# A change to a kernel

A Trainium2 kernel in Tile for eight cores. Each change is traced through the code before it is run; then its result is given, and at the end why.

## The inputs

From the reference program:

~~~python
D_MODEL = 1024
BATCH = 1
SEQ = 1024
DEPTH = 1
GRID_W = 64
CTX_LEN = 256
EPS = 1e-6
N_MOD = 6
D_RNN = 1024
RG_BLOCKS = 8
RG_BLOCK = D_RNN // RG_BLOCKS
CONV_W = 4
CONV_PAD_L = 2
RG_C = 8.0
MLA_HEADS = 8
QK_NOPE = 64
QK_ROPE = 32
V_HEAD = 64
Q_LORA = 256
KV_LORA = 128
ROPE_BASE = 10000.0
ATTN_SCALE = (QK_NOPE + QK_ROPE) ** -0.5
Q_BLOCK = 128
N_BRANCH = 2
N_EXPERTS = 16
CAPACITY_FACTOR = 2
D_EXPERT = 1024
SPLIT_POINTS = (D_RNN, 2 * D_RNN, 2 * D_RNN + Q_LORA, 2 * D_RNN + Q_LORA + KV_LORA, 2 * D_RNN + Q_LORA + KV_LORA + QK_ROPE)
D_IN = 2 * D_RNN + Q_LORA + KV_LORA + QK_ROPE + N_BRANCH * D_MODEL
kernel_name = "hybrid_rglru_mla_ecmoe_diffusion_layer"
~~~

The reference program's inputs, by name, type and shape, before any split over the cores:

~~~text
x: bfloat16 [1, 1024, 1024]
c: bfloat16 [1, 1024]
ctx: bfloat16 [1, 256, 1024]
c_ctx: bfloat16 [1024]
w_ada: bfloat16 [1, 1024, 6144]
b_ada: bfloat16 [1, 6144]
g_norm1: bfloat16 [1, 1024]
g_norm2: bfloat16 [1, 1024]
w_in: bfloat16 [1, 1024, 4512]
conv_w: bfloat16 [1, 4, 1024]
conv_b: bfloat16 [1, 1024]
rg_wa: bfloat16 [1, 2, 8, 128, 128]
rg_ba: bfloat16 [1, 2, 1024]
rg_wx: bfloat16 [1, 2, 8, 128, 128]
rg_bx: bfloat16 [1, 2, 1024]
rg_lambda: bfloat16 [1, 2, 1024]
w_rnn_out: bfloat16 [1, 1024, 1024]
g_q_lora: bfloat16 [1, 256]
w_uq: bfloat16 [1, 256, 768]
g_kv_lora: bfloat16 [1, 128]
w_uk: bfloat16 [1, 128, 512]
w_uv: bfloat16 [1, 128, 512]
g_q_nope: bfloat16 [1, 64]
g_q_rope: bfloat16 [1, 32]
g_k_nope: bfloat16 [1, 64]
g_k_rope: bfloat16 [1, 32]
w_mla_out: bfloat16 [1, 512, 1024]
w_o: bfloat16 [1, 1024, 1024]
w_router: bfloat16 [1, 1024, 16]
w_e_gate: bfloat16 [1, 16, 1024, 1024]
w_e_up: bfloat16 [1, 16, 1024, 1024]
w_e_down: bfloat16 [1, 16, 1024, 1024]
~~~

## The kernel

This version passes the check below. Parts that the changes do not touch are left out, as marked.

~~~python
import numpy as np
from concourse import mybir
import concourse.bass as bass
import concourse.kernels.custom_comms.mesh as mesh
AF = mybir.ActivationFunctionType
ALU = mybir.AluOpType
AX = mybir.AxisListType
BF = mybir.dt.bfloat16
F16 = mybir.dt.float16
F32 = mybir.dt.float32
U32 = mybir.dt.uint32
RG = [list(range(8))]
A8 = ("core_a", "core_b", "hbm")
SCALE = 96.0 ** -0.5
EPS = 1e-6
def input_shard_spec():
    return {
        "x": (None, A8, None),
        "ctx": (None, A8, None),
        "w_ada": (None, None, A8),
        "b_ada": (None, A8),
        "w_uq": (None, None, A8),
# ... lines 23 to 36 left out
    }
def _rope_tables():
    t = np.arange(1024)
    row = (t // 64).astype(np.float64)
    col = (t % 64).astype(np.float64)
    inv = 10000.0 ** (-np.arange(8, dtype=np.float64) / 8)
    ang = np.concatenate([row[:, None] * inv, col[:, None] * inv], axis=1)
    return np.concatenate([np.cos(ang), np.sin(ang)], axis=1).astype(np.float32)
def kernel(tc, ins, outs):
    nc = tc.nc
    out = outs[0]
    V, S, P, T = nc.vector, nc.scalar, nc.gpsimd, nc.tensor
    def gather(o, i, pat="R p f -> S p R f"):
        mesh.tile_mesh_einops_device(tc, o, i, repeat=pat, replica_groups=RG)
    def a2a(o, i, pat="R p S f -> S p R f"):
        mesh.tile_mesh_einops_device(tc, o, i, rearrange=pat, replica_groups=RG)
    tri = (np.arange(128)[None, :] > np.arange(128)[:, None]).astype(np.float32) * np.float32(1e-30)
    cst_np = np.concatenate([np.eye(128, dtype=np.float32), tri, np.tile(np.arange(128, dtype=np.float32), (128, 1))], axis=1)
    cst_d = nc.inline_tensor(cst_np, name="const_tab")
    rope_d = nc.inline_tensor(_rope_tables(), name="rope_tab")
    pid = nc.sync.partition_id()
    SYNC = mybir.DependencyInfo(mybir.DependencyClass.Sync, mybir.DependencyReason.DATA)
# ... lines 59 to 62 left out
    ):
        def pa(dt=F32, name="pa"):
            return PS.tile([128, 512 if dt == F32 else 1024], dt, name=name, tag="a", bufs=5)
        def ps3(name="sps"):
            return PS.tile([128, 3, 512], F32, name=name, tag="S", bufs=1)
        def dma(o, i, eng=None, after=None):
            ins_ = (eng or nc.sync).dma_start(out=o, in_=i)
            if after is not None:
                tc.add_manual_dep(ins_.ins, after.ins.name, SYNC, reason="bandwidth")
            return ins_
        tc.keep_in_program_order(S.preload_act_table_set("natural_log_exp_and_others"))
        E_cm = tc.sbuf_pool(name="early", bufs=1)
        E = E_cm.__enter__()
        xo = C.tile([128, 1024], BF, name="xo")
        dma(xo[:], ins["x"][0, :, :], S)
        cc = E.tile([128, 2, 8], BF, name="cc")
        dma(cc[:, 0, :], ins["c"][0, :].rearrange("(p k) -> p k", k=8))
        dma(cc[:, 1, :], ins["c_ctx"][:].rearrange("(p k) -> p k", k=8))
        cst = C.tile([128, 384], F32, name="cst")
        dma(cst[:], cst_d[:, :])
        idf, tri, iot = cst[:, 0:128], cst[:, 128:256], cst[:, 256:384]
        wad = M.tile([128, 8, 768], BF, name="wad", tag="B4")
        w_ada = ins["w_ada"][0, :, :].rearrange("(p k) n -> p k n", k=8)
        for q in range(2):
            dma(wad[:, 4 * q:4 * q + 4, :], w_ada[:, 4 * q:4 * q + 4, :])
        co = E.tile([32, 1024], BF, name="co", tag="gl")
        dma(co[:], ins["ctx"][0, :, :], S)
        vrow = E.tile([32, 128], BF, name="vrow")
        V.memset(vrow[:], 0.0)
        vrowb = E.tile([32, 128], BF, name="vrowb", tag="krs")
        V.memset(vrowb[:], 0.0)
        dma(vrow[0:6, :], ins["b_ada"][0, :].rearrange("(v n) -> v n", n=128), S)
        dma(vrow[6:14, :], ins["g_norm1"][0, :].rearrange("(v n) -> v n", n=128), S)
        dma(vrow[14:22, :], ins["g_norm2"][0, :].rearrange("(v n) -> v n", n=128), S)
        dma(vrowb[0:4, :], ins["conv_w"][0, :, :], P)
        dma(vrowb[4:5, :], ins["conv_b"][0:1, :], P)
        dma(vrowb[5:7, :], ins["rg_ba"][0, :, :], P)
        dma(vrowb[7:9, :], ins["rg_bx"][0, :, :], P)
        dma(vrowb[9:11, :], ins["rg_lambda"][0, :, :], P)
        dma(vrowb[11:13, :], ins["g_q_lora"][0, :].rearrange("(a n) -> a n", a=2), P)
        dma(vrowb[13:14, :], ins["g_kv_lora"][0:1, :], P)
        dma(vrowb[14:15, 0:64], ins["g_q_nope"][0:1, :], P)
        dma(vrowb[15:16, 0:64], ins["g_k_nope"][0:1, :], P)
        gkr = E.tile([128, 32], BF, name="gkr")
        dma(gkr[:], ins["g_k_rope"][0:1, :].to_broadcast([128, 32]), P)
        gqr = E.tile([128, 32], BF, name="gqr")
        dma(gqr[:], ins["g_q_rope"][0:1, :].to_broadcast([128, 32]), P)
        w_in = ins["w_in"][0, :, :].rearrange("(k p) n -> p k n", p=128)
        w416 = E.tile([128, 8, 416], BF, name="w416", tag="F4")
        dma(w416[:], w_in[:, :, 2048:2464])
        win = E.tile([128, 4, 8, 128], BF, name="win")
        dma(win[:, 0], w_in[:, :, bass.ds(pid * 128, 128)])
        idb = C.tile([128, 128], BF, name="idb")
        V.tensor_copy(idb[:], idf)
        idh = C.tile([128, 128], F16, name="idh")
        V.tensor_copy(idh[:], idf)
        iot16 = C.tile([128, 128], F16, name="iot16")
        V.tensor_copy(iot16[:], iot)
        one1 = C.tile([128, 2], F16, name="one1")
        V.memset(one1[:], 1.0)
        epsc = C.tile([128, 1], F32, name="epsc")
        V.memset(epsc[:], EPS)
        def rstd(o, ss, n):
            np_ = ss.shape[0]
            S.activation(o, ss, AF.Ln, scale=1.0 / n, bias=epsc[0:np_, :])
            S.activation(o, o, AF.Exp, scale=-0.5)
        junk = E.tile([128, 1024], F16, name="junk", tag="H1")
        ss1 = E.tile([128, 1], F32, name="ss1")
        S.activation(junk[:], xo[:], AF.Square, accum_out=ss1[:])
        rs1 = E.tile([128, 1], F32, name="rs1")
        rstd(rs1[:], ss1[:], 1024)
        xn = E.tile([128, 1024], F32, name="xn", tag="F2")
        V.tensor_scalar_mul(xn[:], xo[:], rs1[:])
        se = E.tile([128, 2, 8], F32, name="se")
        S.activation(se[:], cc[:], AF.Exp, scale=-1.0)
        V.tensor_scalar_add(se[:], se[:], 1.0)
        sr = E.tile([128, 2, 8], F32, name="sr")
        V.reciprocal(sr[:], se[:])
        V.tensor_mul(se[:], sr[:], cc[:])
        sil = E.tile([128, 8, 4], F16, name="sil")
# ... lines 143 to 145 left out
        ss2 = E.tile([32, 1], F32, name="ss2")
        S.activation(junk[0:32, :], co[:], AF.Square, accum_out=ss2[:])
        rs2 = E.tile([32, 1], F32, name="rs2")
        rstd(rs2[:], ss2[:], 1024)
        cn = E.tile([32, 1024], F32, name="cn", tag="F3")
        V.tensor_scalar_mul(cn[:], co[:], rs2[:])
        pm = pa()
        for j in range(6):
            for k in range(8):
                T.matmul(pm[:, 4 * j:4 * j + 4], wad[:, k, 128 * j:128 * j + 128], sil[:, k, :], start=k == 0, stop=k == 7)
        pv = pa(BF)
        vT = C.tile([128, 54], F32, name="vT")
        T.transpose(pv[:, 0:32], vrow[:, :], idb[0:32, 0:32])
        V.tensor_copy(vT[:, 0:22], pv[:, 0:22])
        pms = E.tile([128, 6, 4], F32, name="pms")
        V.tensor_copy(pms[:], pm[:, 0:24].rearrange("p (v j) -> p v j", v=6))
        msend = E.tile([128, 6, 2], F32, name="msend")
        pmv = pms[:].rearrange("p v (j h) -> p v j h", h=2)
        V.tensor_add(msend[:], pmv[:, :, :, 0], pmv[:, :, :, 1])
        t_mod = V.tensor_add(msend[:], msend[:], vT[:, 0:6].unsqueeze(2).to_broadcast([128, 6, 2]))
        T.transpose(pv[:, 32:64], vrowb[:, :], idb[0:32, 0:32])
        V.tensor_copy(vT[:, 22:54], pv[:, 32:64])
        mods = C.tile([128, 8, 6, 2], F32, name="mods")
        gather(mods[:].rearrange("p r j l -> p r (j l)"), msend[:].rearrange("p j l -> p (j l)"))
        rope_o = E.tile([128, 32], F32, name="rope_o")
        dma(rope_o[:], rope_d[bass.ds(pid * 128, 128), :], after=t_mod)
        rope_a = E.tile([128, 8, 32], F32, name="rope_a")
        dma(rope_a[:], rope_d[:, :].rearrange("(r p) j -> p r j", p=128), after=t_mod)
        wuq = E.tile([128, 2, 96], BF, name="wuq")
        dma(wuq[:], ins["w_uq"][0, :, :].rearrange("(a p) n -> p a n", p=128), after=t_mod)
        wukv = E.tile([128, 128], BF, name="wukv")
        dma(wukv[:, 0:64], ins["w_uk"][0, :, :], after=t_mod)
        dma(wukv[:, 64:128], ins["w_uv"][0, :, :], after=t_mod)
        wg = E.tile([128, 4, 128], BF, name="wg")
        dma(wg[:, 0:2, :], ins["rg_wa"][0, :, 0, :, :].rearrange("d i j -> i d j"), after=t_mod)
        dma(wg[:, 2:4, :], ins["rg_wx"][0, :, 0, :, :].rearrange("d i j -> i d j"), after=t_mod)
        for i, off in ((1, 1024), (2, 2464), (3, 3488)):
            dma(win[:, i], w_in[:, :, bass.ds(pid * 128 + off, 128)], after=t_mod)
        mv = mods[:].rearrange("p r j l -> p (r j) l").rearrange("p (v k) l -> p v k l", v=6)
        modA = C.tile([128, 8, 2], F32, name="modA")
        V.scalar_tensor_tensor(modA[:], mv[:, 1], 1.0, vT[:, 6:14].unsqueeze(2).to_broadcast([128, 8, 2]), op0=ALU.add, op1=ALU.mult)
        G2 = C.tile([128, 8], F32, name="G2")
        V.scalar_tensor_tensor(G2[:], mv[:, 4, :, 0], 1.0, vT[:, 14:22], op0=ALU.add, op1=ALU.mult)
        hT = E.tile([128, 8, 160], F32, name="hT", tag="F1")
        hhi = E.tile([128, 8, 160], F16, name="hhi", tag="H2")
        hlo = E.tile([128, 8, 160], F16, name="hlo", tag="H3")
        pc = pa()
        for k in range(8):
            T.transpose(pc[:, 32 * k:32 * k + 32], cn[:, 128 * k:128 * k + 128], idf[0:32, 0:32])
        xall = M.tile([128, 8, 8, 160], F16, name="xall", tag="B3")
        for g in range(2):
            px = pa()
            for k in range(4):
                T.transpose(px[:, 128 * k:128 * k + 128], xn[:, 128 * (4 * g + k):128 * (4 * g + k) + 128], idf)
            for k in range(4):
                kk = 4 * g + k
                V.tensor_scalar(hT[:, kk, 0:128], px[:, 128 * k:128 * k + 128], modA[:, kk, 0:1], mv[:, 0, kk, 0:1], op0=ALU.mult, op1=ALU.add)
                S.activation(hT[:, kk, 128:160], pc[:, 32 * kk:32 * kk + 32], AF.Identity, scale=modA[:, kk, 1:2], bias=mv[:, 0, kk, 1:2])
            sl = slice(4 * g, 4 * g + 4)
            V.tensor_copy(hhi[:, sl], hT[:, sl])
            V.tensor_sub(hlo[:, sl], hT[:, sl], hhi[:, sl])
        gather(xall[:].rearrange("p r k t -> p r (k t)"), hhi[:].rearrange("p k t -> p (k t)"))
        pz = pa()
        pzc = pa()
        for g in range(2):
            for i, hh in enumerate((hhi, hlo)):
                for k in range(4 * g, 4 * g + 4):
                    T.matmul(pz[:, 0:416], hh[:, k, 0:128], w416[:, k, :], start=g == 0 and i == 0 and k == 0, stop=g == 1 and i == 1 and k == 7)
        for g in range(2):
            for i, hh in enumerate((hhi, hlo)):
                for k in range(4 * g, 4 * g + 4):
                    T.matmul(pzc[0:32, 0:160], hh[:, k, 128:160], w416[:, k, 256:416], start=g == 0 and i == 0 and k == 0, stop=g == 1 and i == 1 and k == 7)
        zo = E.tile([128, 416], F32, name="zo")
        zc = E.tile([32, 160], F32, name="zc")
        sq = E.tile([128, 3], F32, name="sq")
        sqc = E.tile([32, 2], F32, name="sqc")
        S.activation(junk[:, 0:256], pz[:, 0:256], AF.Square, scale=256 ** -0.5, accum_out=sq[:, 0:1])
        V.tensor_copy(zo[:], pz[:, 0:416])
        S.activation(junk[:, 256:384], pz[:, 256:384], AF.Square, scale=128 ** -0.5, accum_out=sq[:, 1:2])
        S.activation(junk[:, 384:416], pz[:, 384:416], AF.Square, scale=32 ** -0.5, accum_out=sq[:, 2:3])
        rq = E.tile([128, 3], F32, name="rq")
        rstd(rq[:], sq[:], 1.0)
        V.tensor_copy(zc[:], pzc[0:32, 0:160])
        S.activation(junk[0:32, 512:640], pzc[0:32, 0:128], AF.Square, scale=128 ** -0.5, accum_out=sqc[:, 0:1])
        S.activation(junk[0:32, 640:672], pzc[0:32, 128:160], AF.Square, scale=32 ** -0.5, accum_out=sqc[:, 1:2])
        rqc = E.tile([32, 2], F32, name="rqc")
        rstd(rqc[:], sqc[:], 1.0)
        V.tensor_scalar_mul(zo[:, 0:256], zo[:, 0:256], rq[:, 0:1])
        V.tensor_scalar_mul(zo[:, 256:384], zo[:, 256:384], rq[:, 1:2])
        V.scalar_tensor_tensor(zo[:, 384:416], zo[:, 384:416], rq[:, 2:3], gkr[:], op0=ALU.mult, op1=ALU.mult)
        krr = E.tile([128, 32], F32, name="krr")
        rt = E.tile([128, 4, 16], F32, name="rt")
        P.tensor_mul(rt[:, 0, :], zo[:, 384:400], rope_o[:, 0:16])
        P.tensor_mul(rt[:, 1, :], zo[:, 400:416], rope_o[:, 16:32])
        P.tensor_mul(rt[:, 2, :], zo[:, 384:400], rope_o[:, 16:32])
        P.tensor_mul(rt[:, 3, :], zo[:, 400:416], rope_o[:, 0:16])
        P.tensor_sub(krr[:, 0:16], rt[:, 0, :], rt[:, 1, :])
        P.tensor_add(krr[:, 16:32], rt[:, 2, :], rt[:, 3, :])
        V.tensor_scalar_mul(zc[:, 0:128], zc[:, 0:128], rqc[:, 0:1])
        V.scalar_tensor_tensor(zc[:, 128:160], zc[:, 128:160], rqc[:, 1:2], gkr[0:32, :], op0=ALU.mult, op1=ALU.mult)
        pt1 = pa()
        for a in range(2):
            T.transpose(pt1[:, 128 * a:128 * a + 128], zo[:, 128 * a:128 * a + 128], idf)
        T.transpose(pt1[:, 256:384], zo[:, 256:384], idf)
        T.transpose(pt1[:, 384:416], zc[:, 0:128], idf[0:32, 0:32])
        pt2 = pa()
        T.transpose(pt2[0:32, 0:128], krr[:], idf)
        T.transpose(pt2[0:32, 128:160], zc[:, 128:160], idf[0:32, 0:32])
        cs = E.tile([128, 832], F16, name="cs")
        krs = E.tile([32, 320], F16, name="krs", tag="krs")
        for a in range(2):
            S.activation(cs[:, 128 * a:128 * a + 128], pt1[:, 128 * a:128 * a + 128], AF.Copy, scale=vT[:, 33 + a:34 + a])
            V.scalar_tensor_tensor(cs[:, 256 + 128 * a:384 + 128 * a], pt1[:, 128 * a:128 * a + 128], vT[:, 33 + a:34 + a], cs[:, 128 * a:128 * a + 128], op0=ALU.mult, op1=ALU.subtract)
        S.activation(cs[:, 512:672], pt1[:, 256:416], AF.Copy, scale=vT[:, 35:36])
        V.scalar_tensor_tensor(cs[:, 672:832], pt1[:, 256:416], vT[:, 35:36], cs[:, 512:672], op0=ALU.mult, op1=ALU.subtract)
        call = M.tile([128, 8, 832], F16, name="call", tag="B4")
        gather(call[:], cs[:])
        S.copy(krs[:, 0:160], pt2[0:32, 0:160])
        V.tensor_sub(krs[:, 160:320], pt2[0:32, 0:160], krs[:, 0:160])
        kra = E.tile([96, 8, 320], F16, name="kra", tag="F3")
        gather(kra[64:96, :, :], krs[:, :])
        zr = E.tile([128, 1286], F16, name="zr", tag="H2")
        for a, b in ((0, 2), (1026, 1029), (1285, 1286)):
            V.memset(zr[:, a:b], 0.0)
        for h in range(2):
            p = pa()
            for k in range(8):
                mm = T.matmul(p[:], win[:, 0, k, :], xall[:, 4 * h:4 * h + 4, k, 0:128], start=k == 0, stop=k == 7)
            t_z = mm
            S.copy(zr[:, 2 + 512 * h:514 + 512 * h], p[:])
        p = pa()
        for k in range(8):
            T.matmul(p[:, 0:256], win[:, 0, k, :], xall[:, :, k, 128:160], start=k == 0, stop=k == 7)
        S.copy(zr[:, 1029:1285], p[:, 0:256])
        wrnn = E.tile([128, 8, 128], BF, name="wrnn")
        dma(wrnn[:], ins["w_rnn_out"][0, :, :].rearrange("(r p) n -> p r n", p=128), after=t_z)
        wmla = E.tile([64, 8, 128], BF, name="wmla")
        dma(wmla[:], ins["w_mla_out"][0, :, :].rearrange("(r d) n -> d r n", d=64), after=t_z)
        wrt = C.tile([128, 8, 16], BF, name="wrt")
        dma(wrt[:], ins["w_router"][0, :, :].rearrange("(k p) e -> p k e", p=128), after=t_z)
        dg = E.tile([128, 4, 128], BF, name="dg")
        for k in range(4):
            V.tensor_scalar_mul(dg[:, k, :], idb[:], vT[:, 22 + k:23 + k])
        xc = E.tile([128, 1280], F16, name="xc", tag="H1")
        SEG = ((0, 512, 0), (512, 512, 512), (1024, 256, 1027))
        for o0, ln, b0 in SEG:
            p = pa()
            for k in range(4):
                T.matmul(p[:, 0:ln], dg[:, k, :], zr[:, b0 + k:b0 + k + ln], start=k == 0, stop=k == 3)
            V.tensor_scalar_add(xc[:, o0:o0 + ln], p[:, 0:ln], vT[:, 26:27])
        gl = E.tile([128, 1024], F16, name="gl", tag="gl")
        tg = E.tile([128, 2, 1024], F16, name="tg")
        for h in range(2):
            p = pa()
            for k in range(8):
                T.matmul(p[:], win[:, 1, k, :], xall[:, 4 * h:4 * h + 4, k, 0:128], start=k == 0, stop=k == 7)
            S.activation(gl[:, 512 * h:512 * h + 512], p[:], AF.Gelu_apprx_tanh)
        hb = E.tile([128, 4], F32, name="hb")
        V.tensor_scalar_mul(hb[:, 0:4], vT[:, 27:31], 0.5)
        tt = E.tile([128, 2, 1280], F16, name="tt", tag="F5")
        av = [E.tile([128, 1280], F32, name=f"a{d}", tag=("F1", "F2")[d]) for d in range(2)]
        for g in range(4):
            for o0, ln, b0 in SEG:
                p = pa()
                T.matmul(p[:, 0:ln], wg[:, g, :], xc[:, o0:o0 + ln], start=True, stop=True)
                dst = av[g][:, o0:o0 + ln] if g < 2 else tt[:, g - 2, o0:o0 + ln]
                S.activation(dst, p[:, 0:ln], AF.Tanh, scale=0.5, bias=hb[:, g:g + 1])
        for w in range(2):
            for h in range(2):
                p = pa()
                for k in range(8):
                    T.matmul(p[:], win[:, 2 + w, k, :], xall[:, 4 * h:4 * h + 4, k, 0:128], start=k == 0, stop=k == 7)
                S.activation(tg[:, w, 512 * h:512 * h + 512], p[:], AF.Tanh, scale=0.5)
        sp = E.tile([128, 6], F32, name="sp")
        V.tensor_scalar(sp[:, 2:4], vT[:, 31:33], -1.0, 0.0, op0=ALU.mult, op1=ALU.max)
        V.scalar_tensor_tensor(sp[:, 0:2], sp[:, 2:4], 2.0, vT[:, 31:33], op0=ALU.mult, op1=ALU.add)
        S.activation(sp[:, 0:2], sp[:, 0:2], AF.Exp, scale=-1.0)
        S.activation(sp[:, 0:2], sp[:, 0:2], AF.Ln, bias=1.0)
        V.tensor_add(sp[:, 4:6], sp[:, 0:2], sp[:, 2:4])
        sc4 = E.tile([128, 2], F32, name="sc4")
        V.tensor_scalar_mul(sc4[:], sp[:, 4:6], -4.0)
        lnhalf = E.tile([128, 2], F32, name="lnhalf")
        V.memset(lnhalf[:, 0:1], float(np.log(0.5)))
        V.memset(lnhalf[:, 1:2], float(np.float32(1.0) + np.float32(2.0 ** -23)))
        KTh = E.tile([97, 1280], F16, name="KTh")
        KTl = E.tile([96, 1280], F16, name="KTl")
        P.memset(KTh[96:97, :], 1.0)
        for dst, c0 in ((KTh, 0), (KTl, 160)):
            P.tensor_copy(dst[64:96, 0:1024].rearrange("p (r t) -> p r t", r=8), kra[64:96, :, c0:c0 + 128])
            P.tensor_copy(dst[64:96, 1024:1280].rearrange("p (r t) -> p r t", r=8), kra[64:96, :, c0 + 128:c0 + 160])
        ckc = E.tile([128, 2, 8, 32], F16, name="ckc")
        for lo in range(2):
            V.tensor_copy(ckc[:, lo], call[:, :, 640 + 160 * lo:672 + 160 * lo])
        vaug = E.tile([128, 10, 128], F16, name="vaug")
        P.memset(vaug[:, :, 64:128], 1.0)
        qt = M.tile([128, 4096], F32, name="qt", tag="B6")
# ... lines 342 to 347 left out
        r4 = qt[:, 1408:1920].rearrange("p (i r d) -> p i r d", i=4, r=8)
        for i, (tb, gg) in enumerate(((0, 0), (1, 1), (1, 0), (0, 1))):
            P.tensor_mul(ra[:, i], rope_a[:, :, 16 * tb:16 * tb + 16], gqr[:, 16 * gg:16 * gg + 16].unsqueeze(1).to_broadcast([128, 8, 16]))
        gcol = E.tile([128, 2], F32, name="gcol")
        V.memset(gcol[:, 0:1], SCALE)
        V.tensor_scalar_mul(gcol[0:64, 0:1], vT[0:64, 36:37], SCALE)
        for g in range(2):
            p = pa()
            for r in range(4):
                for j, (c0, a) in enumerate(((0, 0), (128, 1), (256, 0), (384, 1))):
                    t_q = T.matmul(p[:, 96 * r:96 * r + 96], call[:, 4 * g + r, c0:c0 + 128], wuq[:, a, :], start=j == 0, stop=j == 3)
            pr4 = p[:, 0:384].rearrange("p (r d) -> p r d", r=4)
            V.tensor_copy(qs[:, 4 * g:4 * g + 4, :], pr4)
            S.activation(sqq[:, 4 * g:4 * g + 4, :], pr4, AF.Square)
        wo = M.tile([128, 8, 1024], BF, name="wo", tag="B0")
        wo_src = ins["w_o"][0, :, :].rearrange("(r p) n -> p r n", p=128)
        for q in range(4):
            dma(wo[:, 2 * q:2 * q + 2, :], wo_src[:, 2 * q:2 * q + 2, :], after=t_q)
        wex = {}
        def load_expert(nm, e, tag, after=None):
            t = M.tile([128, 8, 1024], BF, name=f"we_{nm}{e}", tag=tag)
            src = ins["w_e_" + nm][0, e, :, :].rearrange("(k p) n -> p k n", p=128)
            for q in range(4):
                dma(t[:, 2 * q:2 * q + 2, :], src[:, 2 * q:2 * q + 2, :], after=after)
            wex[nm, e] = t
        load_expert("gate", 0, "B1", t_q)
        load_expert("up", 0, "B2", t_q)
        def kt(tile_, j, np_):
            return tile_[0:np_, 128 * j:128 * j + 128]
        def ck(j, lo):
            b0 = 672 if lo else 512
            if j < 8:
                return call[:, j, b0:b0 + 128]
            return ckc[:, lo, 4 * (j - 8):4 * (j - 8) + 4, :].rearrange("p r t -> p (r t)")
# ... lines 382 to 390 left out
        st = E.tile([128, 26], F32, name="st")
        rst = E.tile([128, 26], F32, name="rst")
        V.tensor_reduce(st[:, 0:8], sqq[:, :, 0:64], axis=AX.X, op=ALU.add)
        V.tensor_reduce(st[:, 8:16], sqq[:, :, 64:96], axis=AX.X, op=ALU.add)
        V.tensor_scalar_mul(st[:, 8:16], st[:, 8:16], 2.0)
        V.tensor_reduce(st[:, 16:26], sqk[:], axis=AX.X, op=ALU.add)
        rstd(rst[:], st[:], 64)
        V.tensor_mul(qn[:, :, 0:64], qs[:, :, 0:64], rst[:, 0:8].unsqueeze(2).to_broadcast([128, 8, 64]))
        P.tensor_mul(qs[:, :, 64:96], qs[:, :, 64:96], rst[:, 8:16].unsqueeze(2).to_broadcast([128, 8, 32]))
        V.tensor_mul(kn[:], kn[:], rst[:, 16:26].unsqueeze(2).to_broadcast([128, 10, 64]))
        x1 = qs[:, :, 64:80]
        x2 = qs[:, :, 80:96]
# ... lines 403 to 408 left out
        QTh = E.tile([97, 1024], F16, name="QTh")
        QTl = E.tile([96, 1024], F16, name="QTl")
        for g, (j0, nj) in enumerate(((0, 4), (4, 4), (8, 2))):
            p = pa()
            for j in range(nj):
                T.transpose(p[0:64, 128 * j:128 * j + 128], kn[:, j0 + j, :], idf)
            o1, o2 = KTh[0:64, 128 * j0:128 * (j0 + nj)], KTl[0:64, 128 * j0:128 * (j0 + nj)]
            pi = p[0:64, 0:128 * nj]
            S.activation(o1, pi, AF.Copy, scale=vT[0:64, 37:38])
            V.scalar_tensor_tensor(o2, pi, vT[0:64, 37:38], o1, op0=ALU.mult, op1=ALU.subtract)
        for g in range(2):
            p = pa()
            for r in range(4):
                T.transpose(p[0:96, 128 * r:128 * r + 128], qn[:, 4 * g + r, :], idf)
            sl = slice(512 * g, 512 * g + 512)
            S.activation(QTh[0:96, sl], p[0:96, :], AF.Copy, scale=gcol[0:96, 0:1])
            V.scalar_tensor_tensor(QTl[:, sl], p[0:96, :], gcol[0:96, 0:1], QTh[0:96, sl], op0=ALU.mult, op1=ALU.subtract)
        bv = []
        for d in range(2):
            a = av[d]
            S.activation(a[:], a[:], AF.Exp, scale=sc4[:, d:d + 1], bias=sc4[:, d:d + 1])
            b = E.tile([128, 1280], F32, name=f"b{d}", tag=("F3", "F4")[d])
            P.tensor_mul(b[:], a[:], a[:])
            S.activation(b[:], b[:], AF.Ln, scale=-1.0, bias=lnhalf[:, 1:2])
            S.activation(b[:], b[:], AF.Exp, scale=0.5, bias=lnhalf[:, 0:1])
            V.scalar_tensor_tensor(tt[:, d, :], tt[:, d, :], 1.0, xc[:], op0=ALU.add, op1=ALU.mult)
            P.tensor_mul(b[:], tt[:, d, :], b[:])
            bv.append(b)
            if d == 0:
                V.tensor_tensor_scan(b[:, 1024:1280], a[:, 1024:1280], b[:, 1024:1280], 0.0, op0=ALU.mult, op1=ALU.add)
                V.tensor_tensor_scan(b[:, 0:1024], a[:, 0:1024], b[:, 0:1024], b[:, 1279:1280], op0=ALU.mult, op1=ALU.add)
            else:
                V.tensor_tensor_scan(b[:, 1024:1280][:, ::-1], a[:, 1024:1280][:, ::-1], b[:, 1024:1280][:, ::-1], 0.0, op0=ALU.mult, op1=ALU.add)
                V.tensor_tensor_scan(b[:, 0:1024][:, ::-1], a[:, 0:1024][:, ::-1], b[:, 0:1024][:, ::-1], b[:, 1024:1025], op0=ALU.mult, op1=ALU.add)
        P.tensor_add(bv[0][:, 0:1024], bv[0][:, 0:1024], bv[1][:, 0:1024])
        rnn = E.tile([128, 1024], F16, name="rnn", tag="H2")
        V.tensor_mul(rnn[:], bv[0][:, 0:1024], gl[:])
        rnall = M.tile([128, 8, 1024], F16, name="rnall", tag="B3")
        gather(rnall[:], rnn[:])
        atall = M.tile([64, 8, 1024], F16, name="atall", tag="B4")
        mer = E.tile([128, 1024], F16, name="mer", tag="H1")
        mall = C.tile([128, 8, 128], F16, name="mall")
        for h in range(2):
            nm = E.tile([128, 4, 97], F32, name="nm", tag="H3")
            P.memset(nm[:], 0.0)
            for r in range(4):
                b = 4 * h + r
                sps = ps3()
                for i, (k0, kl) in enumerate(((0, 512), (512, 512), (1024, 256))):
                    T.matmul(sps[:, i, 0:kl], QTh[0:96, 128 * b:128 * b + 128], KTh[0:96, k0:k0 + kl], start=True, stop=True)
                V.tensor_reduce(nm[:, r, 96:97], sps[:].rearrange("p i k -> p (i k)")[:, 0:1280], axis=AX.X, op=ALU.max)
            p = pa()
            for r in range(4):
                T.transpose(p[0:97, 128 * r:128 * r + 128], nm[:, r, :], idf)
            V.tensor_scalar_mul(QTh[96:97, 512 * h:512 * h + 512], p[96:97, :], -1.0)
        aos = []
        for h in range(2):
            sl = slice(512 * h, 512 * h + 512)
            o = pa(name="o_acc")
            for j in range(10):
                p = pa()
                T.matmul(p[:], kt(KTh, j, 97), QTh[:, sl], start=True, stop=False)
                T.matmul(p[:], kt(KTh, j, 96), QTl[:, sl], start=False, stop=False)
                T.matmul(p[:], kt(KTl, j, 96), QTh[0:96, sl], start=False, stop=True)
                pr = E.tile([128, 512], F16, name="pr", bufs=4)
                S.activation(pr[:], p[:], AF.Exp)
                T.matmul(o[:], vaug[:, j, :], pr[:], start=j == 0, stop=j == 9)
            lg = E.tile([64, 512], F32, name="lg", tag="F1")
            S.activation(lg[:], o[64:128, :], AF.Ln)
            S.activation(lg[:], lg[:], AF.Exp, scale=-1.0)
            ao = E.tile([64, 512], F16, name="ao", bufs=2)
            V.tensor_mul(ao[:], o[0:64, :], lg[:])
            gather(atall[:, :, sl], ao[:])
        pmA = E.tile([128, 1024], F32, name="pmA", tag="F5")
        for h in range(2):
            sl = slice(512 * h, 512 * h + 512)
            p = pa()
            for r in range(8):
                t_r = T.matmul(p[:], wrnn[:, r, :], rnall[:, r, sl], start=r == 0, stop=r == 7)
            V.scalar_tensor_tensor(pmA[:, sl], tg[:, 0, sl], 1.0, p[:], op0=ALU.add, op1=ALU.mult)
        load_expert("down", 0, "B5", t_r)
        load_expert("gate", 1, "B6", t_r)
        load_expert("up", 1, "B3", t_r)
        for h in range(2):
            sl = slice(512 * h, 512 * h + 512)
            p = pa()
            for r in range(8):
                T.matmul(p[:], wmla[:, r, :], atall[:, r, sl], start=r == 0, stop=r == 7)
            t2 = E.tile([128, 512], F32, name="t2", tag="F2")
            V.scalar_tensor_tensor(t2[:], tg[:, 1, sl], 1.0, p[:], op0=ALU.add, op1=ALU.mult)
            V.tensor_add(mer[:, sl], t2[:], pmA[:, sl])
        a2a(mall[:], mer[:].rearrange("p (s t) -> p s t", s=8))
        mb = C.tile([128, 2, 1024], F16, name="mb")
        for i, v in ((0, 2), (1, 5)):
            for g in range(2):
                p = pa()
                for k in range(4):
                    T.transpose(p[:, 128 * k:128 * k + 128], mv[:, v, 4 * g + k, 0:1].to_broadcast([128, 128]), idf)
                S.activation(mb[:, i, 512 * g:512 * g + 512], p[:], AF.Copy, scale=0.5 if i == 0 else 1.0)
        E_cm.__exit__(None, None, None)
        L_cm = tc.sbuf_pool(name="late", bufs=1)
        L = L_cm.__enter__()
        wr32 = L.tile([128, 8, 16], F32, name="wr32")
        V.tensor_copy(wr32[:], wrt[:])
        gw = L.tile([128, 8, 16], F32, name="gw")
        V.tensor_mul(gw[:], wr32[:], G2[:].unsqueeze(2).to_broadcast([128, 8, 16]))
        pl = pa()
        for k in range(8):
            T.matmul(pl[:, 0:16], mv[:, 3, k, 0:1].to_broadcast([128, 128]), wr32[:, k, :], start=k == 0, stop=k == 7)
        lc = L.tile([128, 16], F32, name="lc")
        V.tensor_copy(lc[:], pl[:, 0:16])
        xw = L.tile([128, 1024], F32, name="xw")
        ssp = L.tile([128, 2], F32, name="ssp")
        junk3 = L.tile([128, 1024], F16, name="junk3")
        xwT = L.tile([128, 8, 128], F32, name="xwT")
# ... lines 524 to 536 left out
        ss3 = L.tile([128, 1], F32, name="ss3")
        V.tensor_add(ss3[:], ssp[:, 0:1], ssp[:, 1:2])
        rs3 = L.tile([128, 1], F32, name="rs3")
        rstd(rs3[:], ss3[:], 1024)
        xn2 = L.tile([128, 1024], F16, name="xn2")
# ... lines 542 to 545 left out
        lgt = L.tile([128, 16], F32, name="lgt")
        V.scalar_tensor_tensor(lgt[:], pl[:, 0:16], rs3[:], lc[:], op0=ALU.mult, op1=ALU.add)
        mx = L.tile([128, 1], F32, name="mx")
        V.tensor_reduce(mx[:], lgt[:], axis=AX.X, op=ALU.max, negate=True)
        sm = L.tile([128, 1], F32, name="sm")
        S.activation(lgt[:], lgt[:], AF.Exp, bias=mx[:], accum_out=sm[:])
        V.reciprocal(sm[:], sm[:])
        aff = L.tile([128, 8, 2], F32, name="aff")
        V.tensor_scalar_mul(aff[:].rearrange("p s e -> p (s e)"), lgt[:], sm[:])
        afa = L.tile([128, 8, 2], F32, name="afa")
        a2a(afa[:], aff[:])
        h2a = M.tile([128, 8, 1024], F16, name="h2a", tag="B4")
        gather(h2a[:], xn2[:])
        af16 = L.tile([128, 2, 8, 2], F16, name="af16")
        rowx = [L.tile([128, 2048], F32, name=f"rowx{e}") for e in range(2)]
# ... lines 561 to 570 left out
        for e in range(2):
            rk = pa(name="rk")
            Gs = []
            for b in range(8):
                G = L.tile([128, 1024], F16, name="G", bufs=8)
# ... lines 576 to 584 left out
            rks = L.tile([128, 16], F32, name="rks", bufs=2)
            V.tensor_copy(rks[:], rk[:, 0:16])
            o = L.tile([128, 8, 128], F16, name=f"O{e}")
# ... lines 588 to 591 left out
        for e in range(2):
            xgT = L.tile([128, 8, 128], F16, name=f"xgT{e}")
# ... lines 594 to 604 left out
            hid = L.tile([128, 1024], F16, name=f"hid{e}")
            for g in range(2):
# ... lines 607 to 613 left out
                sg = L.tile([128, 512], F16, name="sg", bufs=2)
# ... lines 615 to 621 left out
            ot = L.tile([128, 1024], F16, name=f"OT{e}")
# ... lines 623 to 627 left out
            gp = L.tile([128, 2], F32, name=f"gp{e}")
            V.tensor_copy(gp[:], p[:, 0:2])
            g1 = L.tile([128, 1], F32, name=f"gv{e}")
            V.tensor_add(g1[:], gp[:, 0:1], gp[:, 1:2])
            gv.append(g1)
            hT_ = L.tile([128, 8, 128], F16, name=f"hidT{e}")
# ... lines 634 to 638 left out
        partt = M.tile([128, 2, 8, 512], F16, name="partt", tag="B1")
        recvt = M.tile([128, 2, 8, 512], F16, name="recvt", tag="B2")
        part = [partt[:, g] for g in range(2)]
        recv = [recvt[:, g] for g in range(2)]
        oall = [M.tile([128, 8, 512], BF, name=f"oall{g}", tag=("B5", "B6")[g]) for g in range(2)]
        for g in range(2):
            sl = slice(512 * g, 512 * g + 512)
            ys = []
            for e in range(2):
# ... lines 648 to 650 left out
                y_ = L.tile([128, 512], F16, name=f"y{e}{g}")
# ... lines 652 to 663 left out
        for g in range(2):
# ... lines 665 to 668 left out
            fob = L.tile([128, 512], BF, name=f"fob{g}")
# ... lines 670 to 674 left out
~~~

## The check

Each version is built for the chip and then run in the instruction-level simulator with its race detector on. The run must end, and the outputs must be finite and agree with the reference within bounds. A version can fail by a data race, a semaphore race, a deadlock, NaN or inf, wrong values, a read of memory that it has not written, or a refusal by the build. The simulator fills memory that was never written with NaN and refuses most reads of bytes that still belong to an earlier tile. Tile gives a tile its slot at its first write; tiles of one tag take their slots in the order in which the code first writes them, while other ready work may be reordered; a deadlock over slots is found when the kernel is built.

## Change 1, to the kernel above

~~~diff
--- before.py
+++ after.py
@@ -112,6 +112,18 @@
         dma(w416[:], w_in[:, :, 2048:2464])
         win = E.tile([128, 4, 8, 128], BF, name="win")
         dma(win[:, 0], w_in[:, :, bass.ds(pid * 128, 128)])
+        rope_o = E.tile([128, 32], F32, name="rope_o")
+        dma(rope_o[:], rope_d[bass.ds(pid * 128, 128), :])
+        rope_a = E.tile([128, 8, 32], F32, name="rope_a")
+        dma(rope_a[:], rope_d[:, :].rearrange("(r p) j -> p r j", p=128))
+        wuq = E.tile([128, 2, 96], BF, name="wuq")
+        dma(wuq[:], ins["w_uq"][0, :, :].rearrange("(a p) n -> p a n", p=128))
+        wukv = E.tile([128, 128], BF, name="wukv")
+        dma(wukv[:, 0:64], ins["w_uk"][0, :, :])
+        dma(wukv[:, 64:128], ins["w_uv"][0, :, :])
+        wg = E.tile([128, 4, 128], BF, name="wg")
+        dma(wg[:, 0:2, :], ins["rg_wa"][0, :, 0, :, :].rearrange("d i j -> i d j"))
+        dma(wg[:, 2:4, :], ins["rg_wx"][0, :, 0, :, :].rearrange("d i j -> i d j"))
         idb = C.tile([128, 128], BF, name="idb")
         V.tensor_copy(idb[:], idf)
         idh = C.tile([128, 128], F16, name="idh")
@@ -162,25 +174,9 @@
         msend = E.tile([128, 6, 2], F32, name="msend")
         pmv = pms[:].rearrange("p v (j h) -> p v j h", h=2)
         V.tensor_add(msend[:], pmv[:, :, :, 0], pmv[:, :, :, 1])
-        t_mod = V.tensor_add(msend[:], msend[:], vT[:, 0:6].unsqueeze(2).to_broadcast([128, 6, 2]))
-        T.transpose(pv[:, 32:64], vrowb[:, :], idb[0:32, 0:32])
-        V.tensor_copy(vT[:, 22:54], pv[:, 32:64])
+        V.tensor_add(msend[:], msend[:], vT[:, 0:6].unsqueeze(2).to_broadcast([128, 6, 2]))
         mods = C.tile([128, 8, 6, 2], F32, name="mods")
         gather(mods[:].rearrange("p r j l -> p r (j l)"), msend[:].rearrange("p j l -> p (j l)"))
-        rope_o = E.tile([128, 32], F32, name="rope_o")
-        dma(rope_o[:], rope_d[bass.ds(pid * 128, 128), :], after=t_mod)
-        rope_a = E.tile([128, 8, 32], F32, name="rope_a")
-        dma(rope_a[:], rope_d[:, :].rearrange("(r p) j -> p r j", p=128), after=t_mod)
-        wuq = E.tile([128, 2, 96], BF, name="wuq")
-        dma(wuq[:], ins["w_uq"][0, :, :].rearrange("(a p) n -> p a n", p=128), after=t_mod)
-        wukv = E.tile([128, 128], BF, name="wukv")
-        dma(wukv[:, 0:64], ins["w_uk"][0, :, :], after=t_mod)
-        dma(wukv[:, 64:128], ins["w_uv"][0, :, :], after=t_mod)
-        wg = E.tile([128, 4, 128], BF, name="wg")
-        dma(wg[:, 0:2, :], ins["rg_wa"][0, :, 0, :, :].rearrange("d i j -> i d j"), after=t_mod)
-        dma(wg[:, 2:4, :], ins["rg_wx"][0, :, 0, :, :].rearrange("d i j -> i d j"), after=t_mod)
-        for i, off in ((1, 1024), (2, 2464), (3, 3488)):
-            dma(win[:, i], w_in[:, :, bass.ds(pid * 128 + off, 128)], after=t_mod)
         mv = mods[:].rearrange("p r j l -> p (r j) l").rearrange("p (v k) l -> p v k l", v=6)
         modA = C.tile([128, 8, 2], F32, name="modA")
         V.scalar_tensor_tensor(modA[:], mv[:, 1], 1.0, vT[:, 6:14].unsqueeze(2).to_broadcast([128, 8, 2]), op0=ALU.add, op1=ALU.mult)
@@ -197,24 +193,34 @@
             px = pa()
             for k in range(4):
                 T.transpose(px[:, 128 * k:128 * k + 128], xn[:, 128 * (4 * g + k):128 * (4 * g + k) + 128], idf)
+            sl = slice(4 * g, 4 * g + 4)
+            pcg = pc[:, 128 * g:128 * g + 128].rearrange("p (k t) -> p k t", k=4)
+            V.tensor_mul(hT[:, sl, 128:160], pcg, modA[:, sl, 1:2].to_broadcast([128, 4, 32]))
+            V.tensor_add(hT[:, sl, 128:160], hT[:, sl, 128:160], mv[:, 0, sl, 1:2].to_broadcast([128, 4, 32]))
             for k in range(4):
                 kk = 4 * g + k
-                V.tensor_scalar(hT[:, kk, 0:128], px[:, 128 * k:128 * k + 128], modA[:, kk, 0:1], mv[:, 0, kk, 0:1], op0=ALU.mult, op1=ALU.add)
-                S.activation(hT[:, kk, 128:160], pc[:, 32 * kk:32 * kk + 32], AF.Identity, scale=modA[:, kk, 1:2], bias=mv[:, 0, kk, 1:2])
-            sl = slice(4 * g, 4 * g + 4)
-            V.tensor_copy(hhi[:, sl], hT[:, sl])
-            V.tensor_sub(hlo[:, sl], hT[:, sl], hhi[:, sl])
+                if k % 2:
+                    S.activation(hT[:, kk, 0:128], px[:, 128 * k:128 * k + 128], AF.Identity, scale=modA[:, kk, 0:1], bias=mv[:, 0, kk, 0:1])
+                else:
+                    V.tensor_scalar(hT[:, kk, 0:128], px[:, 128 * k:128 * k + 128], modA[:, kk, 0:1], mv[:, 0, kk, 0:1], op0=ALU.mult, op1=ALU.add)
+            if g == 0:
+                S.copy(hhi[:, sl], hT[:, sl])
+                P.tensor_sub(hlo[:, sl], hT[:, sl], hhi[:, sl])
+            else:
+                V.tensor_copy(hhi[:, sl], hT[:, sl])
+                V.tensor_sub(hlo[:, sl], hT[:, sl], hhi[:, sl])
         gather(xall[:].rearrange("p r k t -> p r (k t)"), hhi[:].rearrange("p k t -> p (k t)"))
+        pvb = pa(BF)
+        T.transpose(pvb[:, 0:32], vrowb[:, :], idb[0:32, 0:32])
+        V.tensor_copy(vT[:, 22:54], pvb[:, 0:32])
         pz = pa()
         pzc = pa()
-        for g in range(2):
-            for i, hh in enumerate((hhi, hlo)):
-                for k in range(4 * g, 4 * g + 4):
-                    T.matmul(pz[:, 0:416], hh[:, k, 0:128], w416[:, k, :], start=g == 0 and i == 0 and k == 0, stop=g == 1 and i == 1 and k == 7)
-        for g in range(2):
-            for i, hh in enumerate((hhi, hlo)):
-                for k in range(4 * g, 4 * g + 4):
-                    T.matmul(pzc[0:32, 0:160], hh[:, k, 128:160], w416[:, k, 256:416], start=g == 0 and i == 0 and k == 0, stop=g == 1 and i == 1 and k == 7)
+        for i, hh in enumerate((hhi, hlo)):
+            for k in range(8):
+                T.matmul(pz[:, 0:416], hh[:, k, 0:128], w416[:, k, :], start=i == 0 and k == 0, stop=i == 1 and k == 7)
+        for i, hh in enumerate((hhi, hlo)):
+            for k in range(8):
+                T.matmul(pzc[0:32, 0:160], hh[:, k, 128:160], w416[:, k, 256:416], start=i == 0 and k == 0, stop=i == 1 and k == 7)
         zo = E.tile([128, 416], F32, name="zo")
         zc = E.tile([32, 160], F32, name="zc")
         sq = E.tile([128, 3], F32, name="sq")
@@ -277,6 +283,8 @@
         for k in range(8):
             T.matmul(p[:, 0:256], win[:, 0, k, :], xall[:, :, k, 128:160], start=k == 0, stop=k == 7)
         S.copy(zr[:, 1029:1285], p[:, 0:256])
+        for i, off in ((1, 1024), (2, 2464), (3, 3488)):
+            dma(win[:, i], w_in[:, :, bass.ds(pid * 128 + off, 128)], after=t_z)
         wrnn = E.tile([128, 8, 128], BF, name="wrnn")
         dma(wrnn[:], ins["w_rnn_out"][0, :, :].rearrange("(r p) n -> p r n", p=128), after=t_z)
         wmla = E.tile([64, 8, 128], BF, name="wmla")
@@ -293,13 +301,6 @@
             for k in range(4):
                 T.matmul(p[:, 0:ln], dg[:, k, :], zr[:, b0 + k:b0 + k + ln], start=k == 0, stop=k == 3)
             V.tensor_scalar_add(xc[:, o0:o0 + ln], p[:, 0:ln], vT[:, 26:27])
-        gl = E.tile([128, 1024], F16, name="gl", tag="gl")
-        tg = E.tile([128, 2, 1024], F16, name="tg")
-        for h in range(2):
-            p = pa()
-            for k in range(8):
-                T.matmul(p[:], win[:, 1, k, :], xall[:, 4 * h:4 * h + 4, k, 0:128], start=k == 0, stop=k == 7)
-            S.activation(gl[:, 512 * h:512 * h + 512], p[:], AF.Gelu_apprx_tanh)
         hb = E.tile([128, 4], F32, name="hb")
         V.tensor_scalar_mul(hb[:, 0:4], vT[:, 27:31], 0.5)
         tt = E.tile([128, 2, 1280], F16, name="tt", tag="F5")
@@ -310,12 +311,7 @@
                 T.matmul(p[:, 0:ln], wg[:, g, :], xc[:, o0:o0 + ln], start=True, stop=True)
                 dst = av[g][:, o0:o0 + ln] if g < 2 else tt[:, g - 2, o0:o0 + ln]
                 S.activation(dst, p[:, 0:ln], AF.Tanh, scale=0.5, bias=hb[:, g:g + 1])
-        for w in range(2):
-            for h in range(2):
-                p = pa()
-                for k in range(8):
-                    T.matmul(p[:], win[:, 2 + w, k, :], xall[:, 4 * h:4 * h + 4, k, 0:128], start=k == 0, stop=k == 7)
-                S.activation(tg[:, w, 512 * h:512 * h + 512], p[:], AF.Tanh, scale=0.5)
+        tc.keep_in_program_order(S.preload_act_table_set("natural_log_exp_and_others"))
         sp = E.tile([128, 6], F32, name="sp")
         V.tensor_scalar(sp[:, 2:4], vT[:, 31:33], -1.0, 0.0, op0=ALU.mult, op1=ALU.max)
         V.scalar_tensor_tensor(sp[:, 0:2], sp[:, 2:4], 2.0, vT[:, 31:33], op0=ALU.mult, op1=ALU.add)
@@ -423,6 +419,32 @@
             sl = slice(512 * g, 512 * g + 512)
             S.activation(QTh[0:96, sl], p[0:96, :], AF.Copy, scale=gcol[0:96, 0:1])
             V.scalar_tensor_tensor(QTl[:, sl], p[0:96, :], gcol[0:96, 0:1], QTh[0:96, sl], op0=ALU.mult, op1=ALU.subtract)
+        gl = E.tile([128, 1024], F16, name="gl", tag="gl")
+        tg = E.tile([128, 2, 1024], F16, name="tg")
+        for w, dst in ((1, gl[:]), (2, tg[:, 0]), (3, tg[:, 1])):
+            for h in range(2):
+                p = pa()
+                for k in range(8):
+                    T.matmul(p[:], win[:, w, k, :], xall[:, 4 * h:4 * h + 4, k, 0:128], start=k == 0, stop=k == 7)
+                S.copy(dst[:, 512 * h:512 * h + 512], p[:])
+        nm = E.tile([128, 8, 97], F32, name="nm", tag="nm")
+        P.memset(nm[:], 0.0)
+        n3 = E.tile([128, 8, 3], F32, name="n3")
+        def row_max(h):
+            for r in range(4):
+                b = 4 * h + r
+                for i, (k0, kl) in enumerate(((0, 512), (512, 512), (1024, 256))):
+                    sps = PS.tile([128, 512], F32, name="sps", tag="S", bufs=3)
+                    T.matmul(sps[:, 0:kl], QTh[0:96, 128 * b:128 * b + 128], KTh[0:96, k0:k0 + kl], start=True, stop=True)
+                    V.tensor_reduce(n3[:, b, i:i + 1], sps[:, 0:kl], axis=AX.X, op=ALU.max)
+            sl = slice(4 * h, 4 * h + 4)
+            V.tensor_reduce(nm[:, sl, 96], n3[:, sl, :], axis=AX.X, op=ALU.max, negate=True)
+            p = pa()
+            for r in range(4):
+                T.transpose(p[0:97, 128 * r:128 * r + 128], nm[:, 4 * h + r, :], idf)
+            V.tensor_copy(QTh[96:97, 512 * h:512 * h + 512], p[96:97, :])
+        row_max(0)
+        row_max(1)
         bv = []
         for d in range(2):
             a = av[d]
@@ -440,29 +462,10 @@
             else:
                 V.tensor_tensor_scan(b[:, 1024:1280][:, ::-1], a[:, 1024:1280][:, ::-1], b[:, 1024:1280][:, ::-1], 0.0, op0=ALU.mult, op1=ALU.add)
                 V.tensor_tensor_scan(b[:, 0:1024][:, ::-1], a[:, 0:1024][:, ::-1], b[:, 0:1024][:, ::-1], b[:, 1024:1025], op0=ALU.mult, op1=ALU.add)
-        P.tensor_add(bv[0][:, 0:1024], bv[0][:, 0:1024], bv[1][:, 0:1024])
-        rnn = E.tile([128, 1024], F16, name="rnn", tag="H2")
-        V.tensor_mul(rnn[:], bv[0][:, 0:1024], gl[:])
-        rnall = M.tile([128, 8, 1024], F16, name="rnall", tag="B3")
-        gather(rnall[:], rnn[:])
         atall = M.tile([64, 8, 1024], F16, name="atall", tag="B4")
         mer = E.tile([128, 1024], F16, name="mer", tag="H1")
         mall = C.tile([128, 8, 128], F16, name="mall")
-        for h in range(2):
-            nm = E.tile([128, 4, 97], F32, name="nm", tag="H3")
-            P.memset(nm[:], 0.0)
-            for r in range(4):
-                b = 4 * h + r
-                sps = ps3()
-                for i, (k0, kl) in enumerate(((0, 512), (512, 512), (1024, 256))):
-                    T.matmul(sps[:, i, 0:kl], QTh[0:96, 128 * b:128 * b + 128], KTh[0:96, k0:k0 + kl], start=True, stop=True)
-                V.tensor_reduce(nm[:, r, 96:97], sps[:].rearrange("p i k -> p (i k)")[:, 0:1280], axis=AX.X, op=ALU.max)
-            p = pa()
-            for r in range(4):
-                T.transpose(p[0:97, 128 * r:128 * r + 128], nm[:, r, :], idf)
-            V.tensor_scalar_mul(QTh[96:97, 512 * h:512 * h + 512], p[96:97, :], -1.0)
-        aos = []
-        for h in range(2):
+        def attend(h):
             sl = slice(512 * h, 512 * h + 512)
             o = pa(name="o_acc")
             for j in range(10):
@@ -473,12 +476,22 @@
                 pr = E.tile([128, 512], F16, name="pr", bufs=4)
                 S.activation(pr[:], p[:], AF.Exp)
                 T.matmul(o[:], vaug[:, j, :], pr[:], start=j == 0, stop=j == 9)
-            lg = E.tile([64, 512], F32, name="lg", tag="F1")
+            lg = E.tile([64, 512], F32, name="lg", tag="lg")
             S.activation(lg[:], o[64:128, :], AF.Ln)
             S.activation(lg[:], lg[:], AF.Exp, scale=-1.0)
             ao = E.tile([64, 512], F16, name="ao", bufs=2)
             V.tensor_mul(ao[:], o[0:64, :], lg[:])
             gather(atall[:, :, sl], ao[:])
+        attend(0)
+        S.activation(gl[:], gl[:], AF.Gelu_apprx_tanh)
+        S.activation(tg[:].rearrange("p w t -> p (w t)"), tg[:].rearrange("p w t -> p (w t)"), AF.Tanh, scale=0.5)
+        P.tensor_add(bv[0][:, 0:1024], bv[0][:, 0:1024], bv[1][:, 0:1024])
+        rnn = E.tile([128, 1024], F16, name="rnn", tag="H2")
+        V.tensor_mul(rnn[:], bv[0][:, 0:1024], gl[:])
+        rnall = M.tile([128, 8, 1024], F16, name="rnall", tag="B3")
+        gather(rnall[:], rnn[:])
+        tc.keep_in_program_order(S.preload_act_table_set("natural_log_exp_and_others"))
+        attend(1)
         pmA = E.tile([128, 1024], F32, name="pmA", tag="F5")
         for h in range(2):
             sl = slice(512 * h, 512 * h + 512)
~~~

### Trace

1. The diff, in order.
 - The rope_o, rope_a, wuq, wukv and wg loads move up, without `after`.
 - t_mod disappears. The vrowb transpose moves into a new `pvb = pa(BF)`, tag "a".
 - The ctx half of hT becomes two V ops over [128,4,32]. The x half alternates S and V. hhi/hlo for g=0 go to S and P. The pz/pzc loops are reordered.
 - win[:,1:4] loads wait for t_z.
 - gl and tg store raw projections, activated in place after attend(0).
 - A second and a third table preload are added.
 - nm becomes [128,8,97] F32 under its own tag "nm". n3 [128,8,3] F32 is new. sps becomes one bank with bufs=3.
 - lg moves from tag "F1" to tag "lg". The rnn gather moves between attend(0) and attend(1).

2. Does any moved load lose its writer or read too early? Each load still writes its own E tile before its first reader: rope_o before `P.tensor_mul(rt[:, 0, :]...`, wuq before t_q, wg before the gate matmuls. win[:,1:4] is loaded after t_z, and its first reader is now the `for w, dst in` loop, further down. Tile orders the tracked write and reads.

3. vT[:,22:54] is written from pvb[:,0:32]. The first printed reader is `scale=vT[:, 33 + a:34 + a]`, later in the code. modA and G2 use columns 6 to 21, already written. vrowb, tag "krs", is read before krs is first written. That order holds.

4. hT shapes: for g=0, pc[:,0:128] covers k=0..3, and for g=1, pc[:,128:256] covers k=4..7, at 32 columns each. modA[:,sl,1:2] is [128,4,1] broadcast to [128,4,32], and mv[:,0,sl,1:2] matches it. The multiply reads only one PSUM tensor. P.tensor_sub touches SBUF only, so the GpSimd rule on PSUM is kept. S and V share the px bank; Tile serializes same-bank accesses of two engines.

5. pz: start at i=0,k=0 and stop at i=1,k=7 gives 16 matmuls in one group in one bank. pzc is the same in its own bank. The sum has the same terms as before.

6. PSUM space: tag "a" takes 5 banks and tag "S" takes 3 x 1, total 8. The printed lines no longer call ps3. Calls in left-out lines cannot be judged.

7. Row max: b=0 writes n3[:,0,0:1], then 1:2 and 2:3, from 512, 512 and 256 columns; b=7 is the last. For h=0 the reduce over n3[:,0:4,:] writes four values at nm column 96, negated. The old code negated after the transpose with -1.0, so the sign agrees. The transposes give [97,128], and partition 96 is copied to QTh[96:97]. nm is fully zeroed by P.memset first. Each half finishes before attend reads its QTh[:, sl].

8. Slot order of shared tags. "B3": xall is last read by the gl/tg matmuls, before rnall's gather. "B4": call, then atall at attend(0). "F1": hT, then av[0]. "H2": zr, then rnn. "gl": co, then gl. In these, no reader of an old tile sits behind the first write of its successor, so no cycle shows.

9. Tables and rounding: an unpinned switch could leave Tanh or Gelu with a wrong set, but the Trainium skill's ScalarE page says that a back-end pass puts a load before every activation that needs one. The raw values pass through F16 before Gelu and Tanh, a relative error near 5e-4 at most, of the same kind as the F16 outputs already used.

10. Does the early pool still fit? Growth is nm 8*97*4 = 3104, lg 512*4 = 2048 and n3 96, total 5248 bytes. Nothing shrinks: "H3" remains 2560 for hlo, "F1" remains 5120 for hT and av[0]. The total must be formed.

11. Pool M by tag: B0, B1, B2, B4, B5 and B6 at 16384 each (B4 by h2a, B6 by qt and gate 1) make 98304. B3 holds xall, 8*8*160*2 = 20480. M = 118784.

12. Pool C, rounding small tiles to 32: xo 2048, cst 1536, idb/idh/iot16 768, one1 and epsc 64, vT 224, mods 384, modA 64, G2 32, wrt 256, mall 2048, mb 4096. C = 11520.

13. Pool E before the change.
 - Shared tags: F1, F2, F3 and F5 20480; F4 6656 (w416); H1 2560; H2 2592 (zr); H3 2560; gl 2048; krs 640. Sum 37536.
 - Weights: win 8192, wrnn and wmla 4096, dg 1024, wg 1024, wuq 384, wukv 256. Sum 14976, running 52512.
 - Attention: KTh and KTl 5120, QTh and QTl 4096, ckc 1024, vaug 2560, pr 4096, ao 2048. Sum 18944, running 71456.
 - tg 4096, cs 1664, zo 1664, zc 640, rope_a 1024, rope_o 128, krr 128, rt 256. Sum 9600, running 81056.
 - cc 32, vrow 256, gkr and gqr 128, se/sr/sil 192, ss1/rs1/ss2/rs2 128, pms 96, msend 64, sq/sqc/rq/rqc 128, hb/sp/sc4/lnhalf/gcol 160, st and rst 256. Sum 1440, running 82496.

14. Before: 118784 + 11520 + 82496 = 212800. The Trainium skill's SBUF page gives 224 KiB less 16 KiB of descriptor scratch, about 208 KiB = 212992. The old kernel left 192 bytes by the printed tiles. Left-out lines could only add, since qs and ra appear to be views of qt.

15. After: 212800 + 5248 = 218048, which is 5056 above 212992. Could the late pool release something? `E_cm.__exit__` comes after all these tiles, so M, C and E coexist. Could padding alone explain the excess? Rounding accounts for a few hundred bytes at most. Only a usable limit above the stated figure would save it.

16. Weighed: the ordering, shape and sign suspicions of steps 2 to 9 close. The space sum does not, and it would be met at build on every schedule. The uncertainty left is the approximate limit. The forecast is that the build finds no room for the early pool.

Verdict before the run: the build refuses it (chance of passing: 17 in 100).

### Result

The version was refused by the build.

~~~text
ValueError: Not enough space for pool "early" with 85.6875 kb per partition, max_allocated=0 in MemoryType.SB. There was 80.59375 kb per partition left
Pool allocated at kernel.py:90
~~~

## Trying a fix

Step 15 found it: the message's 85.6875 kb is 87744 bytes, the 82496 of step 13 plus 5248, against 82528 left. A repair must save 5216 bytes; `nm` and `lg` give 5152, so `n3` must share a dead slot too.

~~~diff
--- before.py
+++ after.py
@@ -428,7 +428,7 @@
                     T.matmul(p[:], win[:, w, k, :], xall[:, 4 * h:4 * h + 4, k, 0:128], start=k == 0, stop=k == 7)
                 S.copy(dst[:, 512 * h:512 * h + 512], p[:])
-        nm = E.tile([128, 8, 97], F32, name="nm", tag="nm")
+        nm = E.tile([128, 8, 97], F32, name="nm", tag="F4")
         P.memset(nm[:], 0.0)
-        n3 = E.tile([128, 8, 3], F32, name="n3")
+        n3 = E.tile([128, 8, 3], F32, name="n3", tag="H3")
         def row_max(h):
             for r in range(4):
@@ -477,5 +477,5 @@
                 S.activation(pr[:], p[:], AF.Exp)
                 T.matmul(o[:], vaug[:, j, :], pr[:], start=j == 0, stop=j == 9)
-            lg = E.tile([64, 512], F32, name="lg", tag="lg")
+            lg = E.tile([64, 512], F32, name="lg", tag="H3")
             S.activation(lg[:], o[64:128, :], AF.Ln)
             S.activation(lg[:], lg[:], AF.Exp, scale=-1.0)
~~~

The pool returns to 82496 bytes, 32 under the room. In "F4", `nm` (3104 of 6656) sits after the last read of `w416` and before `b1`. In "H3" (2560), `hlo`, `n3` and `lg` follow one another; each last read precedes the next first write, so no slot cycle appears. A left-out line on tag "S", or a fault the refusal hid in the reordered attention, remains the risk. Chance of passing: 83 in 100.

The patched version passed the check.

The run confirms that the early pool now fits and that no fault which the check finds lay behind the refusal; the patched version was not run on a chip. The space is saved, so the patch cures the fault. It adds slot waits: `b1` waits for `nm`, and `lg` for `n3`. "`n3` must share" is too strong: `ckc` could share with `dg` instead. The risk on tag "S" was a guess at left-out lines.

## Why change 1 failed

The rule comes from the message: a pool must fit, when it is allocated, in the SBUF that is left. A tile adds nothing while it lies inside a shared tag that another tile already makes as large. The first kernel kept it so: `nm`, half as long, lay inside "H3", and `lg` inside "F1".

On a chip. The build refuses this version, so no program exists and nothing reaches a chip.

The trace in hindsight. The forecast was right. Steps 10 and 13 decided it: their growth and old pool add up exactly to the pool that the build refused.

Step 14's estimate is too high: for "The old kernel left 192 bytes by the printed tiles" the message gives 82528 − 82496 = 32. Step 15 follows it: its "5056 above 212992" understates the real excess of 5216. The trace's own M, C and limit leave 82688 for the pool, 160 more than the message gives, perhaps because of tiles in left-out lines or a limit slightly under the approximate figure.

Its doubt about a usable limit above the stated figure is settled: there was less room, not more. Step 6 rested partly on left-out lines; the passing run found no fault there.

To carry over. When a change gives a tile its own tag or widens it, add up the pool in bytes per partition: a tile leaving a shared tag for its own costs its full size, times the new tag's `bufs`, if another tile still sets the old tag's maximum. Count the small new tiles too: here, with `nm` and `lg` placed in shared tags, the 96 bytes of `n3` alone would still leave the pool 64 bytes over.
